# Reworked hand-over from the fast up-projection to the down-projection of the conv FFN: a fourth weight slot, new reload order for the accumulator, and reordered vector and scalar work around the second conv tile

A Trainium2 kernel in raw Bass, reviewed for correctness before it was run.

## The reference

~~~python
import jax, jax.numpy as jnp
from jax import lax
import numpy as np
D_MODEL = 1024
BATCH = 1
SEQ = 1024
DEPTH = 2
N_META = 16
HEAD_DIM = 64
RWKV_HEADS = 8
RWKV_WIDTH = RWKV_HEADS * HEAD_DIM
DECAY_LORA = 64
ICLR_LORA = 64
GATE_LORA = 160
GN_EPS = 64e-5
MLA_HEADS = 8
QK_NOPE_DIM = 64
QK_ROPE_DIM = 32
V_HEAD_DIM = 64
Q_LORA_RANK = 256
KV_LORA_RANK = 256
ROPE_THETA = 10000.0
ATTN_BLOCK = 128
MLA_WIDTH = MLA_HEADS * V_HEAD_DIM
D_FF = 2816
CONV_WIDTH = 3
N_BRANCHES = 2
RWKV_COLS = 3 * RWKV_WIDTH + DECAY_LORA + ICLR_LORA + GATE_LORA
MLA_COLS = Q_LORA_RANK + KV_LORA_RANK + QK_ROPE_DIM
GATE_COLS = N_BRANCHES * D_MODEL
IN_COLS = RWKV_COLS + MLA_COLS + GATE_COLS
DEEPNORM_ALPHA = float((2 * DEPTH) ** 0.25)
DEEPNORM_BETA = float((8 * DEPTH) ** -0.25)
LN_EPS = 1e-5
RMS_EPS = 1e-6
kernel_name = "hybrid_rwkv7_mla_convffn_deepnorm"
def _layer_norm(x, g, b):
    xf = x.astype(jnp.float32)
    mu = jnp.mean(xf, axis=-1, keepdims=True)
    var = jnp.mean(jnp.square(xf - mu), axis=-1, keepdims=True)
    return ((xf - mu) * lax.rsqrt(var + LN_EPS) * g + b).astype(x.dtype)
def _rms_norm(x, g):
    xf = x.astype(jnp.float32)
    return (xf * lax.rsqrt(jnp.mean(jnp.square(xf), axis=-1, keepdims=True) + RMS_EPS) * g).astype(x.dtype)
def _shift(x, n):
    return jnp.pad(x, ((0, 0), (n, 0), (0, 0)))[:, : x.shape[1]]
def _rope(x, pos):
    half = x.shape[-1] // 2
    inv_freq = ROPE_THETA ** (-jnp.arange(half, dtype=jnp.float32) / half)
    ang = pos.astype(jnp.float32)[:, None] * inv_freq[None, :]
    cos = jnp.cos(ang)[None, :, None, :]
    sin = jnp.sin(ang)[None, :, None, :]
    x1 = x[..., :half].astype(jnp.float32)
    x2 = x[..., half:].astype(jnp.float32)
    return jnp.concatenate([x1 * cos - x2 * sin, x1 * sin + x2 * cos], axis=-1).astype(x.dtype)
def _wkv7_scan(r, decay, k, v, kk, a):
    B, T, H, N = r.shape
    def step(S, inp):
        r_t, w_t, k_t, v_t, kk_t, a_t = inp
        s_kk = jnp.einsum('bhvk,bhk->bhv', S, kk_t)
        S = (S * w_t[:, :, None, :]
             - s_kk[..., :, None] * (kk_t * a_t)[:, :, None, :]
             + v_t[..., :, None] * k_t[:, :, None, :])
        y_t = jnp.einsum('bhvk,bhk->bhv', S, r_t)
        return S, y_t
    xs = tuple(jnp.moveaxis(t, 1, 0) for t in (r, decay, k, v, kk, a))
    S0 = jnp.zeros((B, H, N, N), dtype=r.dtype)
    _, y = lax.scan(step, S0, xs)
    return jnp.moveaxis(y, 0, 1)
def _rwkv7_mix(p, mu, w0, w_lora_up, a0, a_lora_up, g_lora_up, k_k, k_a, r_k, lnx_g, lnx_b):
    B, T, _ = p.shape
    p = p + (_shift(p, 1) - p) * mu
    splits = np.cumsum([RWKV_WIDTH, RWKV_WIDTH, RWKV_WIDTH, DECAY_LORA, ICLR_LORA]).tolist()
    r, k, v, wd, ad, gd = jnp.split(p, splits, axis=-1)
    w_raw = -jax.nn.softplus(-(w0 + jnp.tanh(wd) @ w_lora_up)) - 0.5
    decay = jnp.exp(-jnp.exp(w_raw.astype(jnp.float32))).astype(p.dtype)
    a = jax.nn.sigmoid(a0 + ad @ a_lora_up)
    g = jax.nn.sigmoid(gd) @ g_lora_up
    def heads(t):
        return t.reshape(B, T, RWKV_HEADS, HEAD_DIM)
    kk = heads(k * k_k).astype(jnp.float32)
    kk = (kk / jnp.maximum(jnp.sqrt(jnp.sum(kk * kk, axis=-1, keepdims=True)), 1e-12)).astype(p.dtype)
    k = k * (1.0 + (a - 1.0) * k_a)
    r_h, k_h, v_h, a_h, w_h = heads(r), heads(k), heads(v), heads(a), heads(decay)
    y = _wkv7_scan(r_h, w_h, k_h, v_h, kk, a_h)
    yf = y.astype(jnp.float32)
    ym = jnp.mean(yf, axis=-1, keepdims=True)
    yv = jnp.mean(jnp.square(yf - ym), axis=-1, keepdims=True)
    yn = ((yf - ym) * lax.rsqrt(yv + GN_EPS)).reshape(B, T, RWKV_WIDTH) * lnx_g + lnx_b
    yn = yn.astype(p.dtype)
    bonus = (jnp.sum(r_h * k_h * r_k, axis=-1, keepdims=True) * v_h).reshape(B, T, RWKV_WIDTH)
    return (yn + bonus) * g
def _causal_attention(q, k, v):
    T = q.shape[1]
    scale = 1.0 / float(np.sqrt(q.shape[-1]))
    bounds = [(0, N_META)] + [(s, min(s + ATTN_BLOCK, T)) for s in range(N_META, T, ATTN_BLOCK)]
    outs = []
    for s, e in bounds:
        sc = jnp.einsum('bqhd,bkhd->bhqk', q[:, s:e], k[:, :e],
                        preferred_element_type=jnp.float32) * scale
        causal = jnp.arange(e)[None, :] <= jnp.arange(s, e)[:, None]
        sc = jnp.where(causal[None, None], sc, -jnp.inf)
        probs = jax.nn.softmax(sc, axis=-1).astype(v.dtype)
        outs.append(jnp.einsum('bhqk,bkhd->bqhd', probs, v[:, :e]))
    return jnp.concatenate(outs, axis=1)
def _mla(p, pos, q_norm_g, w_uq, kv_norm_g, w_uk, w_uv):
    B, T, _ = p.shape
    cq, ckv, kr = jnp.split(p, [Q_LORA_RANK, Q_LORA_RANK + KV_LORA_RANK], axis=-1)
    q = (_rms_norm(cq, q_norm_g) @ w_uq).reshape(B, T, MLA_HEADS, QK_NOPE_DIM + QK_ROPE_DIM)
    q = jnp.concatenate([q[..., :QK_NOPE_DIM], _rope(q[..., QK_NOPE_DIM:], pos)], axis=-1)
    ckv = _rms_norm(ckv, kv_norm_g)
    k_nope = (ckv @ w_uk).reshape(B, T, MLA_HEADS, QK_NOPE_DIM)
    v = (ckv @ w_uv).reshape(B, T, MLA_HEADS, V_HEAD_DIM)
    k_rope = _rope(kr[:, :, None, :], pos)
    k = jnp.concatenate([k_nope, jnp.broadcast_to(k_rope, (B, T, MLA_HEADS, QK_ROPE_DIM))], axis=-1)
    return _causal_attention(q, k, v).reshape(B, T, MLA_WIDTH)
def _conv_ffn(x, w_up, conv_w, conv_b, w_down):
    u = x @ w_up
    u = sum(conv_w[CONV_WIDTH - 1 - j] * _shift(u, j) for j in range(CONV_WIDTH)) + conv_b
    gate, val = jnp.split(u, 2, axis=-1)
    return (jax.nn.silu(gate) * val) @ w_down
def setup_inputs(seed: int = 0) -> dict:
    key = jax.random.key(seed)
    ks = iter(list(jax.random.split(key, 48)))
    L = DEPTH
    beta = DEEPNORM_BETA
    def nrm(shape, scale):
        return scale * jax.random.normal(next(ks), shape, jnp.float32)
    def gain(shape):
        return 1.0 + nrm(shape, 0.02)
    def unif(shape, lo, hi):
        return jax.random.uniform(next(ks), shape, jnp.float32, lo, hi)
    return {
        'x': nrm((BATCH, SEQ, D_MODEL), 1.0),
        'meta_tokens': nrm((N_META, D_MODEL), 1.0),
        'ln_in_g': gain((D_MODEL,)),
        'ln_in_b': nrm((D_MODEL,), 0.02),
        'w_in': nrm((L, D_MODEL, IN_COLS), D_MODEL ** -0.5),
        'mu_shift': unif((L, RWKV_COLS), 0.0, 1.0),
        'w0': unif((L, RWKV_WIDTH), -5.0, 1.0),
        'w_lora_up': nrm((L, DECAY_LORA, RWKV_WIDTH), 0.1),
        'a0': nrm((L, RWKV_WIDTH), 0.5),
        'a_lora_up': nrm((L, ICLR_LORA, RWKV_WIDTH), 0.1),
        'g_lora_up': nrm((L, GATE_LORA, RWKV_WIDTH), GATE_LORA ** -0.5),
        'k_k': 0.85 + nrm((L, RWKV_WIDTH), 0.02),
        'k_a': gain((L, RWKV_WIDTH)),
        'r_k': nrm((L, RWKV_HEADS, HEAD_DIM), 0.1),
        'lnx_g': gain((L, RWKV_WIDTH)),
        'lnx_b': nrm((L, RWKV_WIDTH), 0.02),
        'q_norm_g': gain((L, Q_LORA_RANK)),
        'w_uq': nrm((L, Q_LORA_RANK, MLA_HEADS * (QK_NOPE_DIM + QK_ROPE_DIM)), Q_LORA_RANK ** -0.5),
        'kv_norm_g': gain((L, KV_LORA_RANK)),
        'w_uk': nrm((L, KV_LORA_RANK, MLA_HEADS * QK_NOPE_DIM), KV_LORA_RANK ** -0.5),
        'w_uv': nrm((L, KV_LORA_RANK, MLA_HEADS * V_HEAD_DIM), KV_LORA_RANK ** -0.5),
        'w_proj_rwkv': nrm((L, RWKV_WIDTH, D_MODEL), beta * RWKV_WIDTH ** -0.5),
        'w_proj_mla': nrm((L, MLA_WIDTH, D_MODEL), beta * MLA_WIDTH ** -0.5),
        'w_out': nrm((L, D_MODEL, D_MODEL), beta * D_MODEL ** -0.5),
        'ln1_g': gain((L, D_MODEL)),
        'ln1_b': nrm((L, D_MODEL), 0.02),
        'w_up': nrm((L, D_MODEL, 2 * D_FF), D_MODEL ** -0.5),
        'conv_w': nrm((L, CONV_WIDTH, 2 * D_FF), CONV_WIDTH ** -0.5),
        'conv_b': nrm((L, 2 * D_FF), 0.02),
        'w_down': nrm((L, D_FF, D_MODEL), beta * D_FF ** -0.5),
        'ln2_g': gain((L, D_MODEL)),
        'ln2_b': nrm((L, D_MODEL), 0.02),
    }
def reference(x, meta_tokens, ln_in_g, ln_in_b, w_in, mu_shift, w0, w_lora_up, a0, a_lora_up,
              g_lora_up, k_k, k_a, r_k, lnx_g, lnx_b, q_norm_g, w_uq, kv_norm_g, w_uk, w_uv,
              w_proj_rwkv, w_proj_mla, w_out, ln1_g, ln1_b, w_up, conv_w, conv_b, w_down,
              ln2_g, ln2_b):
    B = x.shape[0]
    meta = jnp.broadcast_to(meta_tokens[None].astype(x.dtype), (B, N_META, D_MODEL))
    h = jnp.concatenate([meta, x], axis=1)
    T = h.shape[1]
    pos = jnp.arange(T, dtype=jnp.int32)
    h = _layer_norm(h, ln_in_g, ln_in_b)
    for l in range(DEPTH):
        p = h @ w_in[l]
        p_rwkv, p_mla, p_gate = jnp.split(p, [RWKV_COLS, RWKV_COLS + MLA_COLS], axis=-1)
        y_rwkv = _rwkv7_mix(p_rwkv, mu_shift[l], w0[l], w_lora_up[l], a0[l], a_lora_up[l],
                            g_lora_up[l], k_k[l], k_a[l], r_k[l], lnx_g[l], lnx_b[l])
        y_mla = _mla(p_mla, pos, q_norm_g[l], w_uq[l], kv_norm_g[l], w_uk[l], w_uv[l])
        gate_rwkv, gate_mla = jnp.split(jax.nn.sigmoid(p_gate), N_BRANCHES, axis=-1)
        mixed = gate_rwkv * (y_rwkv @ w_proj_rwkv[l]) + gate_mla * (y_mla @ w_proj_mla[l])
        h = _layer_norm(DEEPNORM_ALPHA * h + mixed @ w_out[l], ln1_g[l], ln1_b[l])
        f = _conv_ffn(h, w_up[l], conv_w[l], conv_b[l], w_down[l])
        h = _layer_norm(DEEPNORM_ALPHA * h + f, ln2_g[l], ln2_b[l])
    return h[:, N_META:]
_drawn_inputs = setup_inputs
def setup_inputs(seed=0):
    import zlib
    import numpy as np
    out = dict(_drawn_inputs(seed))
    spreads = {}
    factors = {'meta_tokens': 3.58,
     'ln_in_b': 2.774,
     'w_lora_up': 8.0,
     'a0': 4.158,
     'a_lora_up': 2.67,
     'k_k': 8.0,
     'k_a': 8.0,
     'r_k': 3.139,
     'lnx_g': 8.0,
     'lnx_b': 8.0,
     'q_norm_g': 8.0,
     'w_uq': 4.162,
     'kv_norm_g': 8.0,
     'w_uk': 4.572,
     'w_uv': 3.259,
     'w_proj_mla': 3.35,
     'conv_b': 6.552}
    for name, (base, spread) in spreads.items():
        noise = np.random.default_rng([zlib.crc32(name.encode()), seed]).standard_normal(out[name].shape)
        drawn = base * np.exp(spread * noise) if base else spread * noise
        out[name] = __import__('jax').numpy.asarray(drawn.astype(out[name].dtype))
    for name, factor in factors.items():
        out[name] = (out[name] * factor).astype(out[name].dtype)
    return out
~~~

## The kernel before

This version passed the check below.

Parts that the change does not touch are left out, as marked.

~~~python
import itertools
import math
from contextlib import ExitStack
import concourse.bass as bass
from concourse import mybir
F32 = mybir.dt.float32
F32R = mybir.dt.float32r
ACT = mybir.ActivationFunctionType
ALU = mybir.AluOpType
AX = mybir.AxisListType
P = 128
DM = 1024
SEQ = 1024
META = 16
T = SEQ + META
DEPTH = 2
KD = DM // P
NB = 3
NW = 348
TP = NB * NW
CH = 104
NC = T // CH
HEADS = 8
QB = 116
NQ = (T + QB - 1) // QB
HD = 64
RW = HEADS * HD
RT = RW // P
DECAY_LORA, ICLR_LORA, GATE_LORA = 64, 64, 160
G1 = GATE_LORA - P
RCOLS = 3 * RW + DECAY_LORA + ICLR_LORA + GATE_LORA
LORA = 256
LT = LORA // P
NOPE, ROPE = 64, 32
QK = NOPE + ROPE
# ... lines 36 to 38 left out
FF = 2816
FT = FF // P
TD = T // 2
TQ = TD // 2
KF = FT // 2
MF = KD // 2
ORDER = (1, 3, 5, 6, 7, 4, 2)
RING = 14
NU = len(ORDER) * MF
ALPHA = float((2 * DEPTH) ** 0.25)
LN_EPS, RMS_EPS, GN_EPS = 1e-5, 1e-6, 64e-5
DECAY_C = float(2.718281828459045 ** -0.5)
MID = CH // 2 - 1
SB = 26
NBL = CH // SB
LEVELS = [SB, 2 * SB]
MASKED = -3.0e38
KEEP_WARM = 5
# ... lines 57 to 77 left out
class Phase:
    FIRST = 180
    LATE = 3
    def __init__(self, nc, *names):
        self.nc, self.names = nc, names
    def __enter__(self):
        self.stack = ExitStack()
        self.sems = [self.stack.enter_context(self.nc.semaphore(n, num=self.FIRST + i)) for i, n in enumerate(self.names)]
# ... lines 86 to 94 left out
def build(nc, a, out):
# ... lines 96 to 126 left out
    EPS_LN, EPS_RMS, EPS_GN, LN_SCALE = (consts[:, i:i + 1] for i in range(4))
    psum = nc.alloc_psum_tensor("psum", [P, 8, 512], F32)
    pset = [psum[:, 0:NB, 0:NW], psum[:, NB:2 * NB, 0:NW]]
    def dram(name, shape):
        return nc.dram_tensor(name, shape, F32, kind="Internal").ap()
# ... lines 132 to 236 left out
    DEVIATION_AT = ((0, 4), (1, 1))
# ... lines 238 to 468 left out
    def landing(name, l, n):
        return landings.enter_context(nc.semaphore(f"{name}{l}", num=Phase.FIRST - 1 - Phase.LATE * l - n))
# ... lines 471 to 473 left out
    def layer(l):
# ... lines 475 to 508 left out
        with Phase(nc, "raw0_loaded", "raw1_loaded", "hi_done", "split", "used", "act_steps", "dve_steps", "pe_tile",
# ... lines 510 to 633 left out
            def _(act):
# ... lines 635 to 639 left out
                def rms(t, n, name, bias):
                    act.wait_ge(pe_tile, n)
                    if n == 2:
                        act.wait_ge(dves.sem, dves.of(0, "n1"))
                    acts.did(nc.scalar.activation(chunks3(rs[:, :]), pset[t % 2], ACT.Ln, bias=EPS_RMS, scale=1.0 / LORA), "ln_" + name)
                    act.wait_ge(acts.sem, acts.of(0, "ln_" + name))
# ... lines 646 to 718 left out
        NS = len(steps)
# ... lines 720 to 1012 left out
        with Phase(nc, "raw0_loaded", "raw1_loaded", "hi_done", "split", "used", "act_pre", "dve_pre",
# ... lines 1014 to 1052 left out
            def _(pe):
# ... lines 1054 to 1058 left out
                with pe.Fori(0, nt // 2) as i:
                    for s in range(2):
                        pe.wait_ge(apre.sem, apre.of(0, ("raw_a", "raw_b")[s]))
                        pe.wait_ge(acts.sem, acts.of(i, f"raw{s}", 1))
                        tile(i * 2 + (2 + s), s)
                pe.wait_ge(lora_in, 32)
                pe.wait_ge(apre.sem, apre.of(0, "tanh"))
                for s in range(2):
                    rows = slice(s * DECAY_LORA, P if s else DECAY_LORA)
                    pe.wait_ge(acts.sem, acts.of(nt // 2 - 1, f"raw{s}"))
                    product32(pset[s], [(w_l[rows, :], lora_x[rows, :])]).then_inc(lora_up, 1)
                keep_warm(7, 3)
# ... lines 1071 to 1094 left out
            def _(dve):
                dpre.give(dve)
                dves.give(dve)
                def shift(raw, d, dst, m, rows, names, me, d_done):
                    me.did(nc.vector.tensor_tensor(d[rows, :], raw[rows, 0:TP], raw[rows, 1:TP + 1], ALU.subtract), names[0])
                    dve.wait_ge(me.sem, d_done)
# ... lines 1101 to 1110 left out
                with dve.Fori(0, nt // 2) as i:
                    for s in range(2):
                        dve.wait_ge(dves.sem, dves.of(i, f"m{s}", 1))
                        dves.did(nc.vector.tensor_copy(mu[s][:, :], vecs[:, ds(i * 2 + s, 1)]), f"mu{s}")
                        dve.wait_ge(acts.sem, acts.of(i, f"raw{s}"))
                        dve.wait_ge(outs[s].sem, outs[s].of(i))
                        shift(raw_p[s], diff[s], mixed_p[s][:, :], mu[s][:, :], slice(0, P), (f"d{s}", f"m{s}"), dves, dves.of(i, f"d{s}"))
# ... lines 1118 to 1129 left out
        NP_ = 2 * NC
# ... lines 1131 to 1139 left out
        RHO, BETA, KAPPA = 1, 2, 3
        NGT = 4 * RT
        PQ = [slice(0, 4), slice(4, 8), slice(8, NC)]
        CUT = SB // 2
# ... lines 1144 to 1480 left out
        with Phase(nc, "pe_steps", "act_steps", "dve_steps", "chunk0_in", "chunk1_in", "chunk2_in", "inv0_in", "inv1_in", "zeros") as (block, sm):
            pes, acts, dves = Steps(sm[0], pe_n), Steps(sm[1], act_n), Steps(sm[2], dve_n)
            chunk_in, inv_in, zeros = sm[3:6], sm[6:8], sm[8]
            NZERO = 3
            B_AT, B_Y0, B_Y1, B_X, B_XT, B_S0, B_S1 = 0, 2, 3, 4, 5, 6, 7
            TRB = (2, 4, 3, 2)
# ... lines 1487 to 1738 left out
        TOP = 229344 - 4 * KD * TP
# ... lines 1740 to 1758 left out
        mt = after("mt", [P, TP])
        assert cursor[0] <= TOP, (cursor[0], TOP)
        m_hi = place("m_hi", [P, KD, TP], F32R, TOP)
        acc = place("acc", [P, KD, TP], F32, mid_at)
        ROW = (4 * (TP + 2) + 31) // 32 * 32
        low_row = [low_at + ROW * i for i in range(3)]
        tot = place("tot", [P, TP], F32, low_row[2])
        lrs = tot
        early_hi = place("early_hi", [P, 1024], F32R, low_row[0] + 32)
        early_lo = place("early_lo", [P, 1024], F32R, low_row[0] + 32 + 4096)
        early_raw = place("early_raw", [P, 1024], F32, low_row[0] + 32 + 4096)
        cursor[0] = low_row[2] + ROW
        ab = after("ab", [P, KD])
        db = after("db", [P, MF])
        assert cursor[0] <= TOP, (cursor[0], TOP)
        NCONV = 2
        BACK_FIRST, BACK_LAST = (0, 4, 7, 1, 5), (2, 3, 6)
        WP = MF * P
        A11, S2, A12, S1, S3, S4, A22 = range(7)
        PRODUCTS = ("P1", "P6", "P2", "P5", "P7", "P3", "P4")
        piece_hi_w = place("piece_hi_w", [P, 7, WP], F32R, mid_at)
        piece_lo_w = place("piece_lo_w", [P, 7, WP], F32R, mid_at + 7 * 4 * WP)
        acc_row = mid_at + 14 * 4 * WP
        assert acc_row + ROW <= low_at
        raw_g = place("raw_g", [P, 2, WP], F32, w_at)
        raw_v = place("raw_v", [P, 2, WP], F32, w_at + 4096)
        sum1, sum2, sum4 = (place(f"sum{n}", [P, WP], F32, w_at + 8192 + 2048 * i) for i, n in enumerate((1, 2, 4)))
        w_row = [w_at + 14336 + ROW * i for i in range(2)]
        assert w_row[1] + ROW <= w_end
        weight_piece = {A11: raw_g[:, 0, :], A12: raw_g[:, 1, :], S3: raw_v[:, 0, :], A22: raw_v[:, 1, :],
                        S1: sum1[:, :], S2: sum2[:, :], S4: sum4[:, :]}
        TB = 4 * MF * TD
# ... lines 1791 to 1807 left out
        PAIR = 4 * TD
        dw_bytes = 4 * KF * P
        def pieces(name, n, at):
# ... lines 1811 to 1813 left out
            return [(his[:, i, :], los[:, i, :], raws[:, i, :]) for i in range(n)], raws
        def down_slot(name, at):
            return (place(f"{name}_hi", [P, KF * P], F32R, at), place(f"{name}_lo", [P, KF * P], F32R, at + dw_bytes),
                    place(f"{name}_raw", [P, KF * P], F32, at + dw_bytes))
        ring_a, raws_a = pieces("ring_a", 5, base)
        slot_c = down_slot("slot_c", base + 10 * PAIR)
        assert base + 10 * PAIR + 2 * dw_bytes <= mid_at
        ring_b, raws_b = pieces("ring_b", 1, low_row[0])
        xq = place("xq", [P, KF, TD], F32, 16512)
        zq = place("zq", [P, KF, TD], F32, 16512 + KF * PAIR)
        ring_c, raws_c = pieces("ring_c", 5, 16512 + 2 * KF * PAIR)
        assert 16512 + 2 * KF * PAIR + 10 * PAIR <= w_at
        yq = place("yq", [P, KF, TD], F32, TOP)
        ring_d, _ = pieces("ring_d", 2, TOP + KF * PAIR)
        assert TOP + KF * PAIR + 4 * PAIR <= 229344
        ring_e, _ = pieces("ring_e", 1, low_row[1])
        ring = ring_a + ring_b + ring_c + ring_d + ring_e
        assert len(ring) == RING
        slots = [slot_c, down_slot("slot_a", w_at), down_slot("slot_b", w_at + 2 * dw_bytes)]
        assert w_at + 4 * dw_bytes <= w_end
        def ring_slot(x, k):
            return ring[(x * KF + k) % RING]
        ot = [[place(f"ot{h}{i}", [P, 512], F32, base + 2048 * (8 * h + i)) for i in range(SEQ // P)] for h in range(2)]
        cursor[0] = lsq_end
        assert cursor[0] <= 229344, cursor[0]
        assert KD == 8
        low_tiles = place("low_tiles", [P, KD, TP], F32, low_tiles_at)
        low_view = [low_tiles[:, k, :] for k in range(KD)]
        cursor[0] = lsq_end
        sq_sum, sq_tmp, c_mean, dd, d_last, delta = low_view[0], low_view[1:3], low_view[3], low_view[5], low_view[6], low_view[7]
        SHIFT = 3
        DEVIATED = {3: (0, 1), 4: (2, 3), 5: (4, 5), 6: (6,)}
        SUMMED = {4: (1,), 5: (2, 3), 6: (4, 5, 6)}
# ... lines 1847 to 2041 left out
        CONV, FAST = range(NCONV), range(NCONV, FT)
        LAST = FT - 1
# ... lines 2044 to 2055 left out
        TARGETS = {1: ((1, 0), (1, 1), (0, 0), (0, 1)), 5: ((1, 1), (0, 1)), 6: ((1, 1), (0, 0), (0, 1)),
# ... lines 2057 to 2070 left out
        with Phase(nc, "m_raw0_loaded", "m_raw1_loaded", "m_hi_done", "m_split", "m_used", "o_steps", "n1_pe", "n1_act", "n1_dve",
# ... lines 2072 to 2104 left out
            HALF = KD // 2
# ... lines 2106 to 2109 left out
            EARLY = 2
            w_dn = a["w_down"][l]
            w_dn_v = w_dn.rearrange("(k p) n -> p k n", p=P)
            CUTS = ((0, 5), (5, KF))
            BLOCK_AT = {1: (0, 1), 2: (1, 1), 4: (1, 0)}
            SUM_AT = {1: 3, 2: 0, 3: 1, 4: 2}
            SUM_OF = {5: 1, 6: 2, 7: 3, 3: 4}
# ... lines 2117 to 2119 left out
            def down_source(i, j):
# ... lines 2121 to 2123 left out
                return w_dn_v[:, kb * KF:(kb + 1) * KF, mb * MF * P + j * P:mb * MF * P + (j + 1) * P]
            def quarter(lo, hi, kb, c):
                return f_d[kb * KF + lo:kb * KF + hi, :, c * TD:(c + 1) * TD].rearrange("k p t -> p k t")
            def piece_source(i, x, k):
# ... lines 2128 to 2132 left out
            def _(sp):
# ... lines 2134 to 2180 left out
                def raw_value(p):
                    if p > NCONV:
                        sp.wait_ge(w_los.sem, w_los.of(0, f"{A22}_{p - 1}"))
                    sp.dma_start(raw_v[:, :, :].rearrange("p a (k n) -> p (a k) n", n=P), up_source(2 * p + 1)).then_inc(raw_v_in, 16)
                def f_store(p):
                    sp.wait_ge(dves.sem, dves.of(0, f"f{p}"))
                    sp.dma_start(f_d[p], row(p, "cv")[:, 0:T]).then_inc(f_out[p % 2], 16)
                def down_unit(u):
                    x, i, j = down_units[u]
                    if u == 0:
                        sp.wait_ge(pes.sem, pes.of(0, f"P6_{LAST}"))
                    elif u == 1:
                        sp.wait_ge(w_los.sem, w_los.of(0, f"{A22}_{LAST}"))
                    elif u == 2:
                        sp.wait_ge(dves.sem, dves.of(0, f"f{LAST}"))
                    else:
                        sp.wait_ge(pdn.sem, pdn.of(0, done_name(*down_units[u - 3][1:])))
                    raw = slots[u % 3][2][:, :].rearrange("p (k n) -> p k n", n=P)
                    sp.dma_start(raw, down_source(i, j)).then_inc(slot_in[u % 3], 16)
                up_unit(0, 0)
                up_unit(1, 1)
                up_unit(3, 3)
                for k in range(KD):
                    sp.wait_ge(n1.dve.sem, n1.dve.of(0, f"n{k}"))
                    sp.dma_start(acc_d[k], acc[:, k, :]).then_inc(acc_out, 16)
                raw_gate(NCONV)
                raw_value(NCONV)
                f_store(0)
                for p in FAST:
                    if p < LAST:
                        raw_gate(p + 1)
                        raw_value(p + 1)
                    else:
                        down_unit(1)
                        down_unit(0)
                    f_store(p - 1)
                def acc_back(k):
                    sp.dma_start(acc[:, k, :], acc_d[k]).then_inc(acc_in[0 if k in BACK_FIRST else 1], 16)
                sp.wait_ge(pes.sem, pes.of(0, f"P2_{LAST}"))
                acc_back(0)
                sp.wait_ge(pes.sem, pes.of(0, f"P5_{LAST}"))
                sp.wait_ge(f_out[0], 16 * 6)
                sp.wait_ge(f_out[1], 16 * 5)
                sp.dma_start(raws_a[:, :, :], quarter(0, 5, 0, 0)).then_inc(ring_in[0], 16)
                sp.dma_start(raws_b[:, :, :], quarter(5, 6, 0, 0)).then_inc(ring_in[0], 16)
                acc_back(4)
                sp.wait_ge(f_out[0], 16 * (FT // 2))
                acc_back(7)
                sp.wait_ge(pes.sem, pes.of(0, f"P7_{LAST}"))
                acc_back(1)
                sp.wait_ge(pes.sem, pes.of(0, f"P3_{LAST}"))
                sp.dma_start(raws_c[:, :, :], quarter(6, KF, 0, 0)).then_inc(ring_in[1], 16)
                acc_back(5)
                sp.wait_ge(pes.sem, pes.of(0, f"P4_{LAST}"))
                for k in BACK_LAST:
                    acc_back(k)
                down_unit(2)
                f_store(LAST)
                lo, hi = CUTS[0]
                sp.dma_start(zq[:, lo:hi, :], quarter(lo, hi, 1, 1)).then_inc(z_q_in[0], 16)
                for u in range(3, NU):
                    down_unit(u)
                    if u == 3:
                        for b in range(2):
                            sp.wait_ge(f_out[b], 16 * (FT // 2))
                        lo, hi = CUTS[1]
                        sp.dma_start(zq[:, lo:hi, :], quarter(lo, hi, 1, 1)).then_inc(z_q_in[1], 16)
                    if u == 4:
                        sp.dma_start(xq[:, :, :], quarter(0, KF, 0, 0)).then_inc(x_q_in, 16)
                    if u == 5:
                        sp.dma_start(yq[:, :, :], quarter(0, KF, 0, 1)).then_inc(y_q_in, 16)
                    if down_units[u][1:] == (7, 1):
                        for n, (lo, hi) in enumerate(CUTS):
                            sp.wait_ge(p_sum.sem, p_sum.of(0, f"7_{hi - 1}"))
                            sp.dma_start(zq[:, lo:hi, :], quarter(lo, hi, 1, 0)).then_inc(z_q_in[n], 16)
                if l + 1 < DEPTH:
                    sp.wait_ge(pdn.sem, pdn.of(0, done_name(2, 1)))
# ... lines 2258 to 2275 left out
            def _(pool):
# ... lines 2277 to 2291 left out
                split_unit(pool, 0, 0, 1, loaded, hi_done, split, (m_used.sem, m_used.of(3 * KD - 1)))
                pool.wait_ge(n1.dve.sem, n1.dve.of(0, f"d{KD - 1}"))
                split_unit(pool, 1, 1, 1, loaded, hi_done, split, (m_used.sem, m_used.of(3 * KD)))
                split_unit(pool, 2, 1, 2, loaded, hi_done, split, (pes.sem, pes.of(0, "v0")))
                for p in FAST:
                    for q in range(7):
                        pool.wait_ge(w_his.sem, w_his.of(0, f"{q}_{p}"))
                        w_los.did(nc.gpsimd.tensor_tensor(piece_lo_w[:, q, :], weight_piece[q], piece_hi_w[:, q, :], ALU.subtract), f"{q}_{p}")
                for u in range(NU):
                    hi, lo, raw = slots[u % 3]
                    pool.wait_ge(slot_hi.sem, slot_hi.of(0, f"w{u}"))
                    slot_lo.did(nc.gpsimd.tensor_tensor(lo[:, :], raw[:, :], hi[:, :], ALU.subtract), f"w{u}")
                if l + 1 < DEPTH:
                    for s in range(2):
                        pool.wait_ge(next_hi, s + 1)
                        nc.gpsimd.tensor_tensor(w_lo[s][:, :], w_raw[s][:, :], w_hi[s][:, :], ALU.subtract).then_inc(next_lo, 1)
                    pool.wait_ge(next_in[0], 16 * 2)
                    pool.wait_ge(pdn.sem, pdn.of(0, done_name(*down_units[-1][1:])))
                    nc.gpsimd.tensor_tensor(w_hi3[2][:, :], w_raw[0][:, :], consts[:, 4:5].broadcast_to([P, 1024]), ALU.mult).then_inc(next_hi, 1)
# ... lines 2311 to 2313 left out
            def _(pe):
# ... lines 2315 to 2342 left out
                def fast_products(p):
                    first = p == NCONV
                    block_product(p, A11, 0, *h_block(0, 0), False, (acts.sem, acts.of(0, "cg1")) if first else (eva.sem, eva.of(0, f"C11_{p - 1}")))
                    block_product(p, S2, 2, *t_block(2), False, (acts.sem, acts.of(0, "cv1")) if first else (evd.sem, evd.of(0, f"U2_{p - 1}")), 2)
                    block_product(p, A12, 0, *h_block(1, 0), True, (eva.sem, eva.of(0, f"R1_{p}")))
                    block_product(p, S1, 4, *t_block(1), False, (acts.sem, acts.of(0, "cv1")) if first else (evd.sem, evd.of(0, f"C12_{p - 1}")), 1)
                    block_product(p, S3, 6, *t_block(3), False, (acts.sem, acts.of(0, "cv1")) if first else (evd.sem, evd.of(0, f"C21_{p - 1}")), 3)
                    block_product(p, S4, 4, *h_block(1, 1), True, (evd.sem, evd.of(0, f"R5_{p}")))
                    block_product(p, A22, 6, *t_block(4), True, (evd.sem, evd.of(0, f"C22_{p}")), 4)
                def down_product(u, tiles=range(KF)):
                    x, i, j = down_units[u]
                    w_h, w_l_, _ = slots[u % 3]
                    b = down_bank(u)
                    if tiles[0] == 0:
                        pe.wait_ge(slot_lo.sem, slot_lo.of(0, f"w{u}"))
                        if u < 4:
                            if u == 1:
                                pe.wait_ge(evd.sem, evd.of(0, f"U2_{LAST}"))
                            else:
                                pe.wait_ge(evd.sem, evd.of(0, (f"C21_{LAST}", "", f"C12_{LAST}", f"C12_{LAST}")[0 if down_bank(u) == 6 else 2]))
                        else:
                            pe.wait_ge(ddn.sem, ddn.of(0, taken_name(*down_units[u - 4][1:])))
                    for k in tiles:
                        if j == 0:
                            pe.wait_ge(p_lo.sem, p_lo.of(0, f"{i}_{k}"))
                        hi, lo, _ = ring_slot(x, k)
                        for q, (w, t) in enumerate(((w_h, hi), (w_h, lo), (w_l_, hi))):
                            for c in range(2):
                                last = nc.tensor.matmul(psum[:, b + c, 0:TQ], w[:, k * P:(k + 1) * P], t[:, c * TQ:(c + 1) * TQ],
# ... lines 2372 to 2378 left out
                def high_ready(k):
                    pe.wait_ge(n1.act.sem, n1.act.of(0, f"hi{k}"))
                def low_ready(k):
                    pe.wait_ge(n1.dve.sem, n1.dve.of(0, f"lo{k}"))
                def mean(j):
                    if j >= 2:
# ... lines 2385 to 2438 left out
                def shift_inside(k):
# ... lines 2440 to 2443 left out
                    if k == 3:
                        pe.wait_ge(n1.act.sem, n1.act.of(0, "cc0"))
                        shift_pe(pe, n1, 2)
                for i in range(HALF - 2):
# ... lines 2448 to 2478 left out
            def _(act):
# ... lines 2480 to 2515 left out
                def carried(part):
                    act.wait_ge(acc_in[part], 16 * len((BACK_FIRST, BACK_LAST)[part]))
                    for k in (BACK_FIRST, BACK_LAST)[part]:
                        n1.act.did(nc.scalar.activation(acc[:, k, :], acc[:, k, :], ACT.Identity, bias=ab[:, k:k + 1], scale=ALPHA), f"acc{k}")
                p_hi.give(act)
                slot_hi.give(act)
                eva.give(act)
                w_his.give(act)
                this.give(act)
                def tap(p, x_, src, view):
                    at = V_CW + "gv".index(x_) * FT + p
                    acts.did(nc.scalar.activation(view(row(p, "c" + x_)), src, ACT.Identity,
                                                  scale=vecs[:, at + 4 * FT:at + 4 * FT + 1], bias=vecs[:, at + 6 * FT:at + 6 * FT + 1]), f"c{x_}{p}")
                def taken(p, x_):
                    bank = pset["gv".index(x_)]
                    act.wait_ge(pes.sem, pes.of(0, f"{x_}{p}"))
                    if p == 1:
                        act.wait_ge(dves.sem, dves.of(0, "f0"))
                    acts.did(nc.scalar.activation(row(p, "u" + x_)[:, 2:TP + 2].rearrange("p (b n) -> p b n", b=NB), bank, ACT.Copy), f"r{x_}{p}")
                    if (p, x_) == (1, "g"):
                        region_free(act)
                    tap(p, x_, bank, lambda t: chunks3(t[:, :]))
                def region_free(act):
                    act.wait_ge(tsum.sem, tsum.of(0, f"4_{MF - 1}"))
                    act.wait_ge(acc_out, 16 * KD)
                    act.wait_ge(n1.dve.sem, n1.dve.of(0, f"lo{KD - 1}"))
                def gated(p):
                    act.wait_ge(dves.sem, dves.of(0, f"t0g{p}"))
                    acts.did(nc.scalar.activation(row(p, "cg")[:, 0:T], row(p, "cg")[:, 0:T], ACT.Silu), f"s{p}")
# ... lines 2545 to 2556 left out
                def first_out(p):
                    act.wait_ge(pes.sem, pes.of(0, f"P1_{p}"))
                    act.wait_ge(dves.sem, dves.of(0, f"t0v{p - 2}" if p > NCONV else "t0g1"))
                    eva.did(nc.scalar.activation(two(row(p, "uv")[:, 2:2 + TD]), psum[:, 0:2, 0:TQ], ACT.Copy), f"R1_{p}")
                def gate_out_(p):
                    act.wait_ge(pes.sem, pes.of(0, f"P2_{p}"))
                    if p > NCONV:
                        act.wait_ge(dves.sem, dves.of(0, f"t0g{p - 1}"))
                    eva.did(nc.scalar.activation(two(row(p, "ug")[:, 2:2 + TD]), psum[:, 0:2, 0:TQ], ACT.Copy), f"C11_{p}")
                def weight_high(p, q):
                    if q in (A11, A12):
                        act.wait_ge(raw_g_in, 16 * (p - NCONV + 1))
                    elif q == A22:
                        act.wait_ge(raw_v_in, 16 * (p - NCONV + 1))
                    else:
                        act.wait_ge(ssum.sem, ssum.of(0, {S1: "S1", S2: "S2", S3: "S3", S4: "S4"}[q] + f"_{p}"))
                    if p > NCONV:
                        act.wait_ge(pes.sem, pes.of(0, f"{PRODUCTS[q]}_{p - 1}"))
                    w_his.did(nc.scalar.activation(piece_hi_w[:, q, :], weight_piece[q], ACT.Copy), f"{q}_{p}")
                def t_high(n):
                    if n == 1:
                        act.wait_ge(dves.sem, dves.of(0, "f0"))
                    elif n == 4:
                        act.wait_ge(f_out[0], 16)
                    for k in range(MF):
                        act.wait_ge(tsum.sem, tsum.of(0, f"{n}_{k}"))
                        this.did(nc.scalar.activation(t_hi[n][:, k, :], t_raw[n][:, k, :], ACT.Copy), f"{n}_{k}")
                def slot_high(u):
                    hi, lo, raw = slots[u % 3]
                    act.wait_ge(slot_in[u % 3], 16 * (u // 3 + 1))
                    slot_hi.did(nc.scalar.activation(hi[:, :], raw[:, :], ACT.Copy), f"w{u}")
                def piece_high(x, k):
                    i = ORDER[x]
                    n = x * KF + k
                    if n >= RING:
                        act.wait_ge(pdn.sem, pdn.of(0, f"x{ORDER[(n - RING) // KF]}_{(n - RING) % KF}"))
                    if KF <= n < RING:
                        act.wait_ge(dves.sem, dves.of(0, f"f{FT - 1}"))
                        act.wait_ge(f_out[(FT - 1) % 2], 16 * (FT // 2))
                    if i == 1:
                        act.wait_ge(ring_in[0 if k < 6 else 1], 32 if k < 6 else 16)
                    elif i == 3:
                        act.wait_ge(z_q_in[part(k)], 16)
                    elif i == 2:
                        act.wait_ge(z_q_in[part(k)], 32)
                    else:
                        act.wait_ge(p_sum.sem, p_sum.of(0, f"{i}_{k}"))
                    p_hi.did(nc.scalar.activation(ring_slot(x, k)[0], piece_source(i, x, k), ACT.Copy), f"{i}_{k}")
                taken(0, "g")
                taken(0, "v")
                gated(0)
                t_high(3)
                t_high(2)
                taken(1, "g")
                weight_high(NCONV, A11)
                weight_high(NCONV, S2)
                t_high(1)
                weight_high(NCONV, A12)
                weight_high(NCONV, S1)
                gated(1)
                weight_high(NCONV, S3)
                weight_high(NCONV, S4)
                t_high(4)
                weight_high(NCONV, A22)
                taken(1, "v")
                for p in FAST:
                    first_out(p)
                    gate_out_(p)
                    if p < LAST:
                        for q in (A11, S2, A12, S1, S3):
                            weight_high(p + 1, q)
                        fast_tap(p, "g")
                        weight_high(p + 1, S4)
                        fast_tap(p, "v")
                        weight_high(p + 1, A22)
                        gated(p)
                slot_high(0)
                for k in range(6):
                    piece_high(0, k)
                fast_tap(LAST, "g")
                slot_high(1)
                fast_tap(LAST, "v")
                for k in range(6, KF):
                    piece_high(0, k)
                gated(LAST)
                carried(0)
                slot_high(2)
                carried(1)
                for u, (x, i, j) in enumerate(down_units):
                    if x + 1 < len(ORDER):
                        if j == 2:
                            for k in range(3):
                                piece_high(x + 1, k)
                        if j == 3:
                            for k in range(3, KF):
                                piece_high(x + 1, k)
                    if 3 <= u + 2 < NU:
                        slot_high(u + 2)
                for s in range(2 if l + 1 < DEPTH else 0):
                    act.wait_ge(next_in[s], 16)
# ... lines 2657 to 2663 left out
            def _(dve):
# ... lines 2665 to 2720 left out
                n1.dve.give(dve)
                nc.vector.tensor_tensor(acc[:, 0, :], h_hi[:, 0, :], h_lo[:, 0, :], ALU.add).then_inc(first_sum, 1)
                dve.wait_ge(first_sum, 1)
                dve.wait_ge(tot_zero, 1)
                for k in range(KD):
# ... lines 2726 to 2736 left out
                    if k == SHIFT:
                        dve.wait_ge(n1.pe.sem, n1.pe.of(0, f"C{NB - 1}"))
                    outs.did(nc.vector.tensor_tensor(tot[:, :], tot[:, :], acc[:, k, :], ALU.add), f"t{s}")
                    for j in DEVIATED.get(k, ()):
# ... lines 2741 to 2754 left out
                def tap(p, x_, n):
# ... lines 2756 to 2760 left out
                    dves.did(stt(c, t[:, n:T + n], vecs[:, at + 2 * n * FT:at + 2 * n * FT + 1], c, ALU.mult, ALU.add), f"t{n}{x_}{p}")
                def conv(p, x_):
                    tap(p, x_, 1)
                    tap(p, x_, 0)
                def product_of(p):
                    v, g = row(p, "cv")[:, 0:T], row(p, "cg")[:, 0:T]
                    dve.wait_ge(acts.sem, acts.of(0, f"s{p}"))
                    dve.wait_ge(dves.sem, dves.of(0, f"t0v{p}"))
                    dves.did(nc.vector.tensor_tensor(v, v, g, ALU.mult), f"f{p}")
                def token_sum(n, k):
# ... lines 2771 to 2783 left out
                    tsum.did(ins, f"{n}_{k}")
                def token_low(n):
                    for k in range(MF):
                        dve.wait_ge(this.sem, this.of(0, f"{n}_{k}"))
# ... lines 2788 to 2792 left out
                def weight_sum(p, n):
                    tt = nc.vector.tensor_tensor
                    if n == 1:
                        dve.wait_ge(raw_v_in, 16 * (p - NCONV + 1))
                        if p > NCONV:
                            dve.wait_ge(w_los.sem, w_los.of(0, f"{S1}_{p - 1}"))
                        ins = tt(sum1[:, :], raw_v[:, 0, :], raw_v[:, 1, :], ALU.add)
                    elif n == 2:
                        dve.wait_ge(raw_g_in, 16 * (p - NCONV + 1))
                        if p > NCONV:
                            dve.wait_ge(w_los.sem, w_los.of(0, f"{S2}_{p - 1}"))
# ... lines 2804 to 2812 left out
                    ssum.did(ins, f"S{n}_{p}")
                def block_sum(p, name):
                    uv0, uv1, ug1 = (two(row(p, x_)[:, 2 + c * TD:2 + (c + 1) * TD]) for x_, c in (("uv", 0), ("uv", 1), ("ug", 1)))
                    bank, other, out, after_ = {"U2": (2, uv0, uv0, "P6"), "R5": (4, uv0, uv1, "P5"), "C22": (6, uv1, uv1, "P7"),
# ... lines 2817 to 2820 left out
                    else:
                        dve.wait_ge(evd.sem, evd.of(0, f"R5_{p}" if name == "C22" else f"U2_{p}"))
                    if name == "C12" and p == NCONV:
                        dve.wait_ge(pads, 6)
# ... lines 2825 to 2830 left out
                def piece_sum(i, k):
                    src = {5: yq, 6: zq, 7: zq, 4: zq}[i]
                    dst = yq if i == 7 else xq
                    if i == 5:
                        dve.wait_ge(x_q_in, 16)
                        dve.wait_ge(y_q_in, 16)
                    elif i == 6:
                        dve.wait_ge(p_lo.sem, p_lo.of(0, f"5_{k}"))
                    elif i == 4:
                        dve.wait_ge(z_q_in[part(k)], 32)
                        dve.wait_ge(p_lo.sem, p_lo.of(0, f"6_{k}"))
                    p_sum.did(nc.vector.tensor_tensor(dst[:, k, :], src[:, k, :], dst[:, k, :], ALU.subtract), f"{i}_{k}")
                def down_taken(u):
                    x, i, j = down_units[u]
                    dve.wait_ge(pdn.sem, pdn.of(0, done_name(i, j)))
                    if x:
                        dve.wait_ge(ddn.sem, ddn.of(0, taken_name(ORDER[x - 1], j)))
                    b = down_bank(u)
                    for q, (first, c) in enumerate(TARGETS[i]):
                        t = acc[:, j + MF * first, c * TD:(c + 1) * TD].rearrange("p (b n) -> p b n", b=2)
                        ddn.did(nc.vector.tensor_tensor(t, t, psum[:, b:b + 2, 0:TQ], ALU.add), f"d{i}_{j}_{q}")
                def summed(m):
                    if m > 1:
                        dve.wait_ge(n2.dve.sem, n2.dve.of(0, f"t{m - 1}"))
                    n2.dve.did(nc.vector.tensor_tensor(tot[:, :], acc[:, 0, :] if m == 1 else tot[:, :], acc[:, m, :], ALU.add), f"t{m}")
                for n in (1, 3):
                    for k in range(MF):
                        token_sum(n, k)
                conv(0, "g")
                for n in (2, 4):
                    for k in range(MF):
                        token_sum(n, k)
                conv(0, "v")
                product_of(0)
                dve.wait_ge(pes.sem, pes.of(0, "g0"))
                nc.vector.memset(row(NCONV, "ug")[:, 0:2], 0.0).then_inc(pads, 1)
                for n in range(1, 5):
                    weight_sum(NCONV, n)
                token_low(2)
                token_low(1)
                conv(1, "g")
                token_low(3)
                token_low(4)
                conv(1, "v")
                product_of(1)
                for p in FAST:
                    block_sum(p, "U2")
                    block_sum(p, "R5")
                    if p < LAST:
                        weight_sum(p + 1, 1)
                        weight_sum(p + 1, 2)
                    block_sum(p, "C22")
                    if p < LAST:
                        weight_sum(p + 1, 3)
                        weight_sum(p + 1, 4)
                    block_sum(p, "C12")
                    if p == LAST:
                        for k in range(6):
                            piece_low(0, k)
                    tap(p, "g", 1)
                    block_sum(p, "C21")
                    tap(p, "g", 0)
                    if p == LAST:
                        for k in range(6, KF):
                            piece_low(0, k)
                    conv(p, "v")
                    product_of(p)
                n2.dve.give(dve)
                dve.wait_ge(n1.act.sem, n1.act.of(0, f"acc{BACK_LAST[-1]}"))
                for u, (x, i, j) in enumerate(down_units):
                    if u:
                        down_taken(u - 1)
                    if x + 1 < len(ORDER):
                        nxt = ORDER[x + 1]
                        if nxt in (5, 6, 7, 4) and j in (1, 2):
                            for k in (range(6) if j == 1 else range(6, KF)):
                                piece_sum(nxt, k)
                        if j == 2:
# ... lines 2909 to 2928 left out
def _shape_constants():
# ... lines 2930 to 2948 left out
    return {
# ... lines 2950 to 2953 left out
        "c_cos": np.tile(np.concatenate([cos, cos]), (P // ROPE, 1)),
        "c_sin": np.tile(np.concatenate([-sin, sin]), (P // ROPE, 1)),
        "c_reset": reset,
    }
def kernel(**inputs):
# ... lines 2959 to 2963 left out
    for name, array in {**inputs, **_shape_constants()}.items():
        array = np.ascontiguousarray(array)
        arrays[f"in_{name}"] = array
        args[name] = nc.dram_tensor(f"in_{name}", array.shape, mybir.dt.from_np(array.dtype), kind="ExternalInput").ap()
    out = nc.dram_tensor("out_0", (1, SEQ, DM), F32, kind="ExternalOutput").ap()
# ... lines 2969 to 2972 left out
~~~

## The change

The change shortens the gap between the last Strassen-style up-projection products and the first down-projection units. Unit 2 gets its own weight slot, `slot_d`, in memory that frees after `P7_{LAST}`, so its weights no longer wait for the last gated row. The reload of `acc` is reordered so that the first down-projection tile waits only for its own rows. Conv tile 1's value half moves behind the first fast block sums, so the tensor engine gets its split operands earlier.

~~~diff
--- before.py
+++ after.py
@@ -1771,9 +1771,9 @@
         ab = after("ab", [P, KD])
         db = after("db", [P, MF])
         assert cursor[0] <= TOP, (cursor[0], TOP)
         NCONV = 2
-        BACK_FIRST, BACK_LAST = (0, 4, 7, 1, 5), (2, 3, 6)
+        BACK_FIRST, BACK_LAST = (0, 4), (1, 5, 2, 6, 3, 7)
         WP = MF * P
         A11, S2, A12, S1, S3, S4, A22 = range(7)
         PRODUCTS = ("P1", "P6", "P2", "P5", "P7", "P3", "P4")
         piece_hi_w = place("piece_hi_w", [P, 7, WP], F32R, mid_at)
@@ -1828,10 +1828,14 @@
         assert TOP + KF * PAIR + 4 * PAIR <= 229344
         ring_e, _ = pieces("ring_e", 1, low_row[1])
         ring = ring_a + ring_b + ring_c + ring_d + ring_e
         assert len(ring) == RING
+        slot_d = down_slot("slot_d", TOP)
+        assert 2 * dw_bytes <= KF * PAIR // 2 * 2 and TOP + 2 * dw_bytes <= t_at[4][1]
         slots = [slot_c, down_slot("slot_a", w_at), down_slot("slot_b", w_at + 2 * dw_bytes)]
         assert w_at + 4 * dw_bytes <= w_end
+        def slot_of(u):
+            return slot_d if u == 2 else slots[u % 3]
         def ring_slot(x, k):
             return ring[(x * KF + k) % RING]
         ot = [[place(f"ot{h}{i}", [P, 512], F32, base + 2048 * (8 * h + i)) for i in range(SEQ // P)] for h in range(2)]
         cursor[0] = lsq_end
@@ -2191,12 +2195,14 @@
                         sp.wait_ge(pes.sem, pes.of(0, f"P6_{LAST}"))
                     elif u == 1:
                         sp.wait_ge(w_los.sem, w_los.of(0, f"{A22}_{LAST}"))
                     elif u == 2:
+                        sp.wait_ge(pes.sem, pes.of(0, f"P7_{LAST}"))
+                    elif u == 5:
                         sp.wait_ge(dves.sem, dves.of(0, f"f{LAST}"))
                     else:
                         sp.wait_ge(pdn.sem, pdn.of(0, done_name(*down_units[u - 3][1:])))
-                    raw = slots[u % 3][2][:, :].rearrange("p (k n) -> p k n", n=P)
+                    raw = slot_of(u)[2][:, :].rearrange("p (k n) -> p k n", n=P)
                     sp.dma_start(raw, down_source(i, j)).then_inc(slot_in[u % 3], 16)
                 up_unit(0, 0)
                 up_unit(1, 1)
                 up_unit(3, 3)
@@ -2210,42 +2216,35 @@
                     if p < LAST:
                         raw_gate(p + 1)
                         raw_value(p + 1)
                     else:
+                        down_unit(0)
                         down_unit(1)
-                        down_unit(0)
                     f_store(p - 1)
                 def acc_back(k):
                     sp.dma_start(acc[:, k, :], acc_d[k]).then_inc(acc_in[0 if k in BACK_FIRST else 1], 16)
-                sp.wait_ge(pes.sem, pes.of(0, f"P2_{LAST}"))
-                acc_back(0)
                 sp.wait_ge(pes.sem, pes.of(0, f"P5_{LAST}"))
                 sp.wait_ge(f_out[0], 16 * 6)
                 sp.wait_ge(f_out[1], 16 * 5)
                 sp.dma_start(raws_a[:, :, :], quarter(0, 5, 0, 0)).then_inc(ring_in[0], 16)
                 sp.dma_start(raws_b[:, :, :], quarter(5, 6, 0, 0)).then_inc(ring_in[0], 16)
+                down_unit(2)
+                acc_back(0)
+                sp.wait_ge(pes.sem, pes.of(0, f"P3_{LAST}"))
+                sp.dma_start(raws_c[:, :, :], quarter(6, KF, 0, 0)).then_inc(ring_in[1], 16)
                 acc_back(4)
                 sp.wait_ge(f_out[0], 16 * (FT // 2))
-                acc_back(7)
-                sp.wait_ge(pes.sem, pes.of(0, f"P7_{LAST}"))
-                acc_back(1)
-                sp.wait_ge(pes.sem, pes.of(0, f"P3_{LAST}"))
-                sp.dma_start(raws_c[:, :, :], quarter(6, KF, 0, 0)).then_inc(ring_in[1], 16)
-                acc_back(5)
                 sp.wait_ge(pes.sem, pes.of(0, f"P4_{LAST}"))
                 for k in BACK_LAST:
                     acc_back(k)
-                down_unit(2)
                 f_store(LAST)
-                lo, hi = CUTS[0]
-                sp.dma_start(zq[:, lo:hi, :], quarter(lo, hi, 1, 1)).then_inc(z_q_in[0], 16)
                 for u in range(3, NU):
                     down_unit(u)
                     if u == 3:
                         for b in range(2):
                             sp.wait_ge(f_out[b], 16 * (FT // 2))
-                        lo, hi = CUTS[1]
-                        sp.dma_start(zq[:, lo:hi, :], quarter(lo, hi, 1, 1)).then_inc(z_q_in[1], 16)
+                        for n, (lo, hi) in enumerate(CUTS):
+                            sp.dma_start(zq[:, lo:hi, :], quarter(lo, hi, 1, 1)).then_inc(z_q_in[n], 16)
                     if u == 4:
                         sp.dma_start(xq[:, :, :], quarter(0, KF, 0, 0)).then_inc(x_q_in, 16)
                     if u == 5:
                         sp.dma_start(yq[:, :, :], quarter(0, KF, 0, 1)).then_inc(y_q_in, 16)
@@ -2297,9 +2296,9 @@
                     for q in range(7):
                         pool.wait_ge(w_his.sem, w_his.of(0, f"{q}_{p}"))
                         w_los.did(nc.gpsimd.tensor_tensor(piece_lo_w[:, q, :], weight_piece[q], piece_hi_w[:, q, :], ALU.subtract), f"{q}_{p}")
                 for u in range(NU):
-                    hi, lo, raw = slots[u % 3]
+                    hi, lo, raw = slot_of(u)
                     pool.wait_ge(slot_hi.sem, slot_hi.of(0, f"w{u}"))
                     slot_lo.did(nc.gpsimd.tensor_tensor(lo[:, :], raw[:, :], hi[:, :], ALU.subtract), f"w{u}")
                 if l + 1 < DEPTH:
                     for s in range(2):
@@ -2350,9 +2349,9 @@
                     block_product(p, S4, 4, *h_block(1, 1), True, (evd.sem, evd.of(0, f"R5_{p}")))
                     block_product(p, A22, 6, *t_block(4), True, (evd.sem, evd.of(0, f"C22_{p}")), 4)
                 def down_product(u, tiles=range(KF)):
                     x, i, j = down_units[u]
-                    w_h, w_l_, _ = slots[u % 3]
+                    w_h, w_l_, _ = slot_of(u)
                     b = down_bank(u)
                     if tiles[0] == 0:
                         pe.wait_ge(slot_lo.sem, slot_lo.of(0, f"w{u}"))
                         if u < 4:
@@ -2528,10 +2527,8 @@
                                                   scale=vecs[:, at + 4 * FT:at + 4 * FT + 1], bias=vecs[:, at + 6 * FT:at + 6 * FT + 1]), f"c{x_}{p}")
                 def taken(p, x_):
                     bank = pset["gv".index(x_)]
                     act.wait_ge(pes.sem, pes.of(0, f"{x_}{p}"))
-                    if p == 1:
-                        act.wait_ge(dves.sem, dves.of(0, "f0"))
                     acts.did(nc.scalar.activation(row(p, "u" + x_)[:, 2:TP + 2].rearrange("p (b n) -> p b n", b=NB), bank, ACT.Copy), f"r{x_}{p}")
                     if (p, x_) == (1, "g"):
                         region_free(act)
                     tap(p, x_, bank, lambda t: chunks3(t[:, :]))
@@ -2581,9 +2578,9 @@
                     for k in range(MF):
                         act.wait_ge(tsum.sem, tsum.of(0, f"{n}_{k}"))
                         this.did(nc.scalar.activation(t_hi[n][:, k, :], t_raw[n][:, k, :], ACT.Copy), f"{n}_{k}")
                 def slot_high(u):
-                    hi, lo, raw = slots[u % 3]
+                    hi, lo, raw = slot_of(u)
                     act.wait_ge(slot_in[u % 3], 16 * (u // 3 + 1))
                     slot_hi.did(nc.scalar.activation(hi[:, :], raw[:, :], ACT.Copy), f"w{u}")
                 def piece_high(x, k):
                     i = ORDER[x]
@@ -2612,13 +2609,13 @@
                 weight_high(NCONV, S2)
                 t_high(1)
                 weight_high(NCONV, A12)
                 weight_high(NCONV, S1)
-                gated(1)
                 weight_high(NCONV, S3)
                 weight_high(NCONV, S4)
                 t_high(4)
                 weight_high(NCONV, A22)
+                gated(1)
                 taken(1, "v")
                 for p in FAST:
                     first_out(p)
                     gate_out_(p)
@@ -2630,18 +2627,18 @@
                         fast_tap(p, "v")
                         weight_high(p + 1, A22)
                         gated(p)
                 slot_high(0)
+                slot_high(1)
                 for k in range(6):
                     piece_high(0, k)
                 fast_tap(LAST, "g")
-                slot_high(1)
                 fast_tap(LAST, "v")
+                slot_high(2)
                 for k in range(6, KF):
                     piece_high(0, k)
                 gated(LAST)
                 carried(0)
-                slot_high(2)
                 carried(1)
                 for u, (x, i, j) in enumerate(down_units):
                     if x + 1 < len(ORDER):
                         if j == 2:
@@ -2844,8 +2841,10 @@
                     x, i, j = down_units[u]
                     dve.wait_ge(pdn.sem, pdn.of(0, done_name(i, j)))
                     if x:
                         dve.wait_ge(ddn.sem, ddn.of(0, taken_name(ORDER[x - 1], j)))
+                    else:
+                        dve.wait_ge(n1.act.sem, n1.act.of(0, f"acc{j + MF}"))
                     b = down_bank(u)
                     for q, (first, c) in enumerate(TARGETS[i]):
                         t = acc[:, j + MF * first, c * TD:(c + 1) * TD].rearrange("p (b n) -> p b n", b=2)
                         ddn.did(nc.vector.tensor_tensor(t, t, psum[:, b:b + 2, 0:TQ], ALU.add), f"d{i}_{j}_{q}")
@@ -2866,21 +2865,25 @@
                 nc.vector.memset(row(NCONV, "ug")[:, 0:2], 0.0).then_inc(pads, 1)
                 for n in range(1, 5):
                     weight_sum(NCONV, n)
                 token_low(2)
+                conv(1, "g")
                 token_low(1)
-                conv(1, "g")
                 token_low(3)
-                token_low(4)
-                conv(1, "v")
-                product_of(1)
                 for p in FAST:
                     block_sum(p, "U2")
                     block_sum(p, "R5")
+                    if p == NCONV:
+                        token_low(4)
+                        block_sum(p, "C22")
                     if p < LAST:
                         weight_sum(p + 1, 1)
                         weight_sum(p + 1, 2)
-                    block_sum(p, "C22")
+                    if p == NCONV:
+                        conv(1, "v")
+                        product_of(1)
+                    else:
+                        block_sum(p, "C22")
                     if p < LAST:
                         weight_sum(p + 1, 3)
                         weight_sum(p + 1, 4)
                     block_sum(p, "C12")
@@ -2895,9 +2898,8 @@
                             piece_low(0, k)
                     conv(p, "v")
                     product_of(p)
                 n2.dve.give(dve)
-                dve.wait_ge(n1.act.sem, n1.act.of(0, f"acc{BACK_LAST[-1]}"))
                 for u, (x, i, j) in enumerate(down_units):
                     if u:
                         down_taken(u - 1)
                     if x + 1 < len(ORDER):
~~~

## The check

The check is the build for the chip, then a run in the instruction-level simulator with its race detector on. The run must end, and the outputs must be finite and agree with the reference within bounds. The ways it can end:

A. it passes
B. a data race: two accesses to the same memory (SBUF, PSUM or DRAM) that nothing orders, a PSUM bank conflict among them
C. a semaphore race: a wait that different increments can meet, or an increment or clear that is not ordered with a wait and can change what the wait sees
D. deadlock or hang: instructions wait on each other for ever, whether the build finds the cycle, the simulator stops, or the run times out
E. NaN or inf turns up in an output or on the way
F. wrong values: finite, but they differ from the reference by more than the check allows
G. a read of memory that was never written or still holds another tile's data, or an access out of bounds
H. the build refuses the kernel: no space, an operand or instruction that the hardware rules do not allow, or a check of the builder such as low-precision accumulation
I. the chip stops the program with an error

## The review, before the run

**Address arithmetic.** `TOP` is 229344 − 4·8·1044 = 195936. `dw_bytes` is 5632 and `PAIR` is 2080. `slot_d` therefore covers `TOP` to `TOP`+11264: the high part comes first, and the raw and low parts share the second half. `yq = place("yq", [P, KF, TD], F32, TOP)` covers `TOP` to `TOP`+22880. `slot_d` lies wholly inside `yq`, and the first new assertion merely says that it fits there.

**`slot_d` against `yq` (least trusted).**
- Readers: ScalarE and GpSimd read the raw part for unit 2. TensorE reads the high and low parts in `down_product(2)`.
- Overwriter: `sp.dma_start(yq[:, :, :], quarter(0, KF, 0, 1))`, issued right after `down_unit(5)`.
- Before the change, `down_unit(5)` fell into the `else` branch and waited on `pdn` for `down_units[2]`, so the `yq` load followed unit 2.
- Now `elif u == 5:` waits only for `dves.of(0, f"f{LAST}")`, which is met long before. That suffices for `slot_b`, whose first user is now unit 5, but not for `yq`.
- The last useful wait on the sync queue is in `down_unit(4)`, for the end of unit 1. Unit 2 starts on TensorE just then and reads `slot_d` for 11·3·2 = 66 matmuls.
- The `xq` load and unit 5's load in between do not wait for unit 2. `x_q_in` and `y_q_in` guard only the readers of those buffers.
- As the Trainium skill's overview says, engines run independently and only semaphores order them, so the `yq` write and unit 2's matmul reads are unordered.
- The hidden tensor stream could save this only if unit 2 finished before unit 1. That is implausible, since `down_taken` consumes the units in order.

**`slot_d` load.** It waits for `P7_{LAST}`, the last product on `t_block(3)`. The second assertion keeps it below `t_at[4][1]`. The `t_at` table is not shown, so a small doubt stays.

**`slot_in[2]`.** Unit 2 brings it to 16 and unit 5 to 32. Unit 5 is issued after units 0 and 1 finish. Unit 0 needs every `p_lo`, hence `piece_high(0, 10)`, which ScalarE runs after `slot_high(2)`. The wait for 16 cannot be met by unit 5's increments. Safe.

**`acc` reload.**
- `acc_in` reaches 32 and 96, matching tuple lengths 2 and 6.
- Row 0 (bytes 0–4176) covers high pieces 0, 1 and 80 bytes of 2; it follows P5 and P7.
- Row 4 (16704–20880) covers low pieces 1 to 3; it follows P3.
- The other rows follow P4 and all eleven even stores, which frees `acc_row`. Safe.

**`down_taken` on `acc`.** For x = 0 it waits for `acc{j + MF}`. The carry order 0,4,1,5,2,6,3,7 puts `acc{j}` earlier. Later x chain through `ddn`. Safe.

**Units 0 and 1 swapped on the sync queue.** `P6_{LAST}` and `w_los` of `A22_{LAST}` need nothing from `f_store(20)` or later. No cycle.

**`zq`.** Both cuts now load after unit 0 and both `f_out` waits. Counts stay at 16 and then 32. Safe.

**Conv tile 1 moved on VectorE.**
- `gated(1)` needs `t0g1`, which comes before the fast loop. `taken(1, "v")` follows, giving `cv1` for P6.
- `token_low(4)` comes before C22, and P4 needs both.
- `weight_sum(3, 1)` and `weight_sum(3, 2)` need raw loads issued before `f_store(1)`. No cycle.
- Relative order inside `acts`, `dves`, `evd` and `ssum` is unchanged.
- `first_out(2)` already wrote `row(2, "uv")` without waiting for `t0v1`, so that row does not share with conv 1's value row.

**Removed `f0` wait in `taken`.** For `"v"`, `gated(1)` covers it, because `t0g1` follows `f0`. For `"g"`, `gated(0)` covers the taps that read the old `ug` row. Full safety depends on the hidden `row` mapping.

**Numerics.** The arithmetic and accumulation order do not change.

Chances: A 6%, B 85%, C 2%, D 2%, E 0.5%, F 2%, G 0.5%, H 1.5%, I 0.5%.

Forecast: B

## The result

The version failed with a data race.

~~~text
RaceCondition: Single-core race (core 0)
WRITE(yq_10324) without proper synchronization with prior op READ(slot_d_hi_10331) which is Pool instruction #310, but this WRITE is only synchronized with Pool instructions through #309. The current op is SDMA packets on HWDGE queue of SP (qSPDynamicHW) engines 0,1,2,3,4,5,6,7,8,9,10,11,12,13,14,15 (#551 on engine 0).
Prior Instruction I-11161 :  PL TensorTensor wait:S[slot_hi]>=31 out=[dt.float32r@slot_d_lo_10332_set:[[1408, 128], [1, 1408]]] in=[dt.float32@slot_d_raw_10333_set:[[1408, 128], [1, 1408]], dt.float32r@slot_d_hi_10331_set:[[1408, 128], [1, 1408]]] op=AluOpType.subtract  update:S[slot_lo]++1
Current Instruction I-10710 :  SP DMACopy out=[dt.float32@yq_10324_set:[[5720, 128], [520, 11], [1, 520]]] in=[dt.float32@f_scratch_set+520:[[1040, 128], [133120, 11], [1, 520]]] queue=qSPDynamicHW mode=Copy oob_is_err=True cce_op=AluOpType.bypass single_packet=False ant_dge_precooked=True  update:S[y_in_q]+=16
~~~

## The repair

A later version passed the same check. Against the failing version:

~~~diff
--- before.py
+++ after.py
@@ -2193,18 +2193,19 @@
                     x, i, j = down_units[u]
                     if u == 0:
                         sp.wait_ge(pes.sem, pes.of(0, f"P6_{LAST}"))
                     elif u == 1:
                         sp.wait_ge(w_los.sem, w_los.of(0, f"{A22}_{LAST}"))
                     elif u == 2:
                         sp.wait_ge(pes.sem, pes.of(0, f"P7_{LAST}"))
                     elif u == 5:
                         sp.wait_ge(dves.sem, dves.of(0, f"f{LAST}"))
+                        sp.wait_ge(pdn.sem, pdn.of(0, done_name(*down_units[2][1:])))
                     else:
                         sp.wait_ge(pdn.sem, pdn.of(0, done_name(*down_units[u - 3][1:])))
                     raw = slot_of(u)[2][:, :].rearrange("p (k n) -> p k n", n=P)
                     sp.dma_start(raw, down_source(i, j)).then_inc(slot_in[u % 3], 16)
                 up_unit(0, 0)
                 up_unit(1, 1)
                 up_unit(3, 3)
                 for k in range(KD):
                     sp.wait_ge(n1.dve.sem, n1.dve.of(0, f"n{k}"))
~~~

## Why

**The shared bytes.** `slot_d = down_slot("slot_d", TOP)` and `yq = place("yq", [P, KF, TD], F32, TOP)` start at the same address.

- `dw_bytes` is 4·11·128 = 5632, so `slot_d` fills 11264 bytes from `TOP`: the high part first, then the raw and low parts together.
- `yq` fills 11·2080 = 22880 bytes from `TOP`, so it contains all of `slot_d`.
- The message agrees: 1408 elements for the slot's tensors and a row of 5720 elements for `yq`.

The load of `yq` must therefore follow every use of `slot_d`, which `slot_of` gives to unit 2 alone.

**The two accesses.** The write is `sp.dma_start(yq[:, :, :], quarter(0, KF, 0, 1))`. Its source offset in the message, 520, is `c * TD` for c = 1. The prior read is the GpSimd split for unit 2, `slot_lo.did(nc.gpsimd.tensor_tensor(lo[:, :], raw[:, :], hi[:, :], ALU.subtract), f"w{u}")`.

**What orders them.** On the sync queue, `down_unit(4)` waits for `done_name(*down_units[4 - 3][1:])`, the end of unit 1. The `xq` load, `down_unit(5)` and the `yq` load follow.

In the failing version `down_unit(5)` took `elif u == 5:` and waited only for `dves.of(0, f"f{LAST}")`. Neither wait reaches the unit 2 split:

- The end of unit 1 implies that TensorE passed `slot_lo.of(0, f"w{u}")` for u = 1, and so that GpSimd finished that split. GpSimd issues one subtraction per unit in order, so the next one is unit 2's. This fits "only synchronized with Pool instructions through #309" with the conflict at #310.
- `f{LAST}` follows `gated(LAST)` on ScalarE, which comes after `slot_high(2)`. It orders the ScalarE write of the high part, but says nothing of the GpSimd read.

The matmuls of unit 2, which read the high and low parts, are left unordered by the same gap. The checker stopped at the GpSimd read, so no run shows a report on them.

**How the change opened it.** Before it, unit 2 lived in `slots[2]`, which does not overlap `yq`. `down_unit(5)` waited for unit 2 because it reused that slot. With unit 2 moved, unit 5 no longer needed the wait for its own slot, but the `yq` load behind it had just come to need it.

**The repair.** One line is added under `elif u == 5:`: `sp.wait_ge(pdn.sem, pdn.of(0, done_name(*down_units[2][1:])))`. TensorE can finish unit 2 only after waiting for `w2` on `slot_lo`, so this wait covers the GpSimd split as well as the matmuls. The `yq` load comes later on the same sync queue. The line cures the fault; it adds the missing order and hides nothing. The retained wait for `f{LAST}`, which `f_store(LAST)` has already made earlier on the same queue, played no part in the race.

**Not settled.** The evidence does not say which layer raised the report. The count 31 would be 28 + 3 if `slot_hi.give(act)` adds one for each of the 28 units first, but the `Steps` class is left out. Nothing shows whether the bytes were overwritten too early in the simulated timing. Placing the wait directly before the `yq` load, so that unit 5's weights could start earlier, is not run.

## On a chip

Yes, it could do harm: by the code, nothing keeps the `yq` load from overwriting the weights that TensorE still reads for unit 2, which would give finite but wrong sums. The Trainium skill's architecture overview says that the engines run in parallel and synchronise only through semaphores. Whether the load would in fact arrive early is a matter of timing that no run shows.

## The review in hindsight

The review was right in both place and letter. The deciding step was to set `slot_d` and `yq` side by side at `TOP`, and then to ask which wait before the `yq` load still named unit 2. It found that `elif u == 5:` had taken that wait away, and that `down_unit(4)` reaches only unit 1.

There is one flaw. The review lists "ScalarE and GpSimd read the raw part for unit 2", and builds the race on the matmuls only. The line `tensor_tensor(lo[:, :], raw[:, :], hi[:, :], ALU.subtract)` also reads the high part and writes the low part, and it was this GpSimd read of `slot_d_hi` that the checker reported. Following the end of unit 1 back through `slot_lo` to GpSimd would have shown that its order stops at unit 1's split.

## What to carry to other kernels

When a buffer is moved to new memory, list every other tensor placed on those bytes and find, for each later write there, the wait that follows the last use on each engine. A wait dropped because its own slot no longer needs it may also have ordered the transfers issued behind it on the same queue. Trace a completion wait back through each engine it implies: here the end of unit 1 covered GpSimd only up to unit 1's split, and a wait for the end of unit 2 covered both GpSimd and TensorE.
